# A change to a kernel

A Trainium2 kernel in raw Bass. Each change is traced through the code before it is run; then its result is given, and at the end why.

## The inputs

From the reference program:

~~~python
D_MODEL = 1024
BATCH = 1
SEQ = 256
DEPTH = 2
CONV_CH = 512
CONV_K = 3
GLA_HEADS = 4
GLA_DK = 64
GLA_DV = 128
GLA_KW = GLA_HEADS * GLA_DK
GLA_VW = GLA_HEADS * GLA_DV
GLA_RANK = 16
GLA_TAU = 16.0
GLA_CHUNK = 64
N_BRANCH = 2
IN_SIZES = (CONV_CH, CONV_CH, CONV_CH, GLA_KW, GLA_KW, GLA_VW, GLA_VW, GLA_RANK, D_MODEL, D_MODEL)
IN_COLS = 3 * CONV_CH + 2 * GLA_KW + 2 * GLA_VW + GLA_RANK + 2 * D_MODEL
D_FF = 2816
N_EXPERTS = 8
TOP_K = 2
D_FF_EXPERT = 3584
N_DENSE = (DEPTH + 1) // 2
N_MOE = DEPTH // 2
EPS = 1e-6
kernel_name = "hybrid_conv_gla_moe_block"
_drawn_inputs = setup_inputs
def setup_inputs(seed: int = 0) -> dict:
    key = jax.random.key(seed)
    ks = jax.random.split(key, 24)
    f32 = jnp.float32
    def nrm(k, shape, fan_in):
        return jax.random.normal(k, shape, f32) * (fan_in ** -0.5)
    def gain(k, shape):
        return 1.0 + 0.02 * jax.random.normal(k, shape, f32)
    return {
        "x": jax.random.normal(ks[0], (BATCH, SEQ, D_MODEL), f32),
        "ln1_g": gain(ks[1], (DEPTH, D_MODEL)),
        "w_in": nrm(ks[2], (DEPTH, D_MODEL, IN_COLS), D_MODEL),
        "w_a2": nrm(ks[3], (DEPTH, GLA_RANK, GLA_KW), GLA_RANK),
        "b_a": 0.1 * jax.random.normal(ks[4], (DEPTH, GLA_KW), f32),
        "conv_w": nrm(ks[5], (DEPTH, CONV_K, CONV_CH), CONV_K),
        "gla_norm_g": gain(ks[6], (DEPTH, GLA_DV)),
        "w_branch": nrm(ks[7], (DEPTH, N_BRANCH, CONV_CH, D_MODEL), CONV_CH),
        "w_out": nrm(ks[8], (DEPTH, D_MODEL, D_MODEL), D_MODEL),
        "ln2_g": gain(ks[9], (DEPTH, D_MODEL)),
        "ffn_w_gate": nrm(ks[10], (N_DENSE, D_MODEL, D_FF), D_MODEL),
        "ffn_w_up": nrm(ks[11], (N_DENSE, D_MODEL, D_FF), D_MODEL),
        "ffn_w_down": nrm(ks[12], (N_DENSE, D_FF, D_MODEL), D_FF),
        "w_router": nrm(ks[13], (N_MOE, D_MODEL, N_EXPERTS), D_MODEL),
        "moe_w_gate": nrm(ks[14], (N_MOE, N_EXPERTS, D_MODEL, D_FF_EXPERT), D_MODEL),
        "moe_w_up": nrm(ks[15], (N_MOE, N_EXPERTS, D_MODEL, D_FF_EXPERT), D_MODEL),
        "moe_w_down": nrm(ks[16], (N_MOE, N_EXPERTS, D_FF_EXPERT, D_MODEL), D_FF_EXPERT),
        "final_g": gain(ks[17], (D_MODEL,)),
    }
def setup_inputs(seed=0):
    import zlib
    import numpy as np
    out = dict(_drawn_inputs(seed))
    spreads = {}
    factors = {}
    for name, (base, spread) in spreads.items():
        noise = np.random.default_rng([zlib.crc32(name.encode()), seed]).standard_normal(out[name].shape)
        drawn = base * np.exp(spread * noise) if base else spread * noise
        out[name] = __import__('jax').numpy.asarray(drawn.astype(out[name].dtype))
    for name, factor in factors.items():
        out[name] = (out[name] * factor).astype(out[name].dtype)
    return out
~~~

## The kernel

This version passes the check below. Parts that the changes do not touch are left out, as marked.

~~~python
from contextlib import ExitStack
import numpy as np
import concourse.bass as bass
from concourse import mybir
F32 = mybir.dt.float32
# ... lines 6 to 11 stand in the diff
P = 128
D = 1024
SEQ = 256
TB = SEQ // P
KT = D // P
DEPTH = 2
# ... lines 18 to 22 left out
DV = 128
KW = HEADS * DK
VW = HEADS * DV
HP = HEADS // 2
RANK = 16
TAU = 16.0
L = 64
NCH = SEQ // L
FF = 2816
NE = 8
TOPK = 2
# ... lines 34 to 38 left out
PIECE = CHUNK // 2
R = 6
# ... lines 41 to 54 left out
MIX_PIECES = 2 * MIX_CHUNKS
UNIT_NAMES = (["alow"] + [w[0] for w in WIN[2:]] + [f"ya{n}" for n in range(4)] + [f"yb{n}" for n in range(4)]
              + [f"wo{n}" for n in range(4)])
UNIT = {name: n for n, name in enumerate(UNIT_NAMES)}
UNIT_BANK = {"v0": 4, "v1": 5, **{name: n % 4 for n, name in enumerate(UNIT_NAMES)}}
# ... lines 60 to 63 left out
FFN_PIECES = 6 * STEPS
# ... lines 65 to 69 left out
G_AT = [0, 2 * KT]
# ... lines 71 to 78 left out
SLOTS = 96
GROUPS = SLOTS // 32
LV = (SEQ - 1) // SLOTS
EXTRA = (SEQ * TOPK) // (SLOTS + 1)
MAX_ITEMS = NE + EXTRA
LAST = NE - 1
QUARTERS = 4
QW = D // QUARTERS
MIX_BASE = [0, MIX_PIECES + FFN_PIECES]
FFN_BASE = MIX_PIECES
MOE_BASE = 2 * MIX_PIECES + FFN_PIECES
# ... lines 90 to 99 left out
K_BASE = K_PW + HEADS
K_TRI, K_ONE, K_IOTA, K_RESET = (K_BASE + P * n for n in range(4))
# ... lines 102 to 108 stand in the diff
def constants():
    c = np.zeros((P, K_ALL), np.float32)
# ... lines 111 to 118 left out
        c[:, K_LVL + n * L:K_LVL + (n + 1) * L] = (j // (2 * m) == i // (2 * m)) & (i // m % 2 == 1) & (j // m % 2 == 0)
# ... lines 120 to 125 stand in the diff
    return c
def trunk(nc, x_d, ln1_d, w_in_d, w_al_d, w_a2_d, small_d, gla_g_d, w_br_d, w_out_d, ln2_d, fg_d, fu_d, fd_d,
          w_r_d, eg_d, eu_d, ed_d, fin_d, const_d, out_d):
    with ExitStack() as ctx:
        def sb(name, shape, dt=F32):
            return ctx.enter_context(nc.sbuf_tensor(name, shape, dt))
        def sem(name):
            return ctx.enter_context(nc.semaphore(name))
        bank = [ctx.enter_context(nc.psum_tensor(f"bank{n}", [P, 512], F32)) for n in range(8)]
        WORK = 16904
        mem = sb("mem", [P, R * CHUNK + WORK])
        def raw(slot, first=0, size=CHUNK):
# ... lines 138 to 142 left out
        const = sb("const", [P, K_END])
        x = sb("x", [P, TB, D])
        gain = sb("gain", [P, D])
        xt_hi = sb("xt_hi", [P, KT, SEQ], F32R)
        xt_lo = sb("xt_lo", [P, KT, SEQ], F32R)
        area = sb("area", [P, 5632], F32R)
        ya_hi, ya_lo = (area[:, n * 1024:(n + 1) * 1024].rearrange("p (b t) -> p b t", b=CB) for n in (0, 1))
        yb_hi, yb_lo = (area[:, n * 1024:(n + 1) * 1024].rearrange("p (b t) -> p b t", b=CB) for n in (2, 3))
# ... lines 151 to 157 stand in the diff
        FETCH_AT = KEY_AT + KEYS * SEQ // 2
        hn_rows = nc.dram_tensor("hn_rows", (SEQ * QUARTERS, QW), F32, kind="Internal").ap()
        y_rows = nc.dram_tensor("y_rows", (LAST * SLOTS, D), F32, kind="Internal").ap()
        key_cols = nc.dram_tensor("key_cols", (KEYS, SEQ), F16, kind="Internal").ap()
# ... lines 162 to 170 stand in the diff
            if len(shape) == 1:
                return flat
            names = "abcd"[:len(shape)]
            spec = f"p ({' '.join(names)}) -> p {' '.join(names)}"
            return flat.rearrange(spec, **dict(zip(names, shape)))
# ... lines 176 to 192 left out
        KEPT = WORK - 4096
        assert KEPT >= max(R * CHUNK, 12808)
        hn = carve(KEPT, TB, D)
        gate = carve(KEPT, 2, KT, SEQ)
# ... lines 197 to 203 stand in the diff
        key_rows = carve(KEY_AT, KEYS * SEQ // 2).bitcast(F16).rearrange("p (i t) -> p i t", i=KEYS)
        fetched = carve(FETCH_AT, GROUPS * QW)
# ... lines 206 to 223 left out
        rs = sb("rs", [P, TB])
        oss = sb("oss", [P, TB, HEADS])
        ors = sb("ors", [P, TB, HEADS])
        keys = sb("keys", [P, TB, MAX_ITEMS + 1])
        gates = sb("gates", [P, TB, MAX_ITEMS + 1])
        items = sb("items", [P, 1 + MAX_ITEMS], I32)
# ... lines 230 to 236 stand in the diff
        gain_in, gain_spread = sem("gain_in"), sem("gain_spread")
        al_in, al_hi, al_lo, al_full = (sem(n) for n in ("al_in", "al_hi", "al_lo", "al_full"))
        raw_in = [sem(f"raw_in{n}") for n in range(R)]
        moe_in = [sem(f"moe_in{n}") for n in range(RING)]
        half_used = sem("half_used")
        hi_done, lo_done, piece_used = sem("hi_done"), sem("lo_done"), sem("piece_used")
        turned = sem("turned")
        y_full = sem("y_full")
        x_new = sem("x_new")
        sq_done, hn_done = sem("sq_done"), sem("hn_done")
        sq_half, ms_done, rs_done, oms_done, ors_done = (
            sem(n) for n in ("sq_half", "ms_done", "rs_done", "oms_done", "ors_done"))
        th_done, tl_done = sem("th_done"), sem("tl_done")
# ... lines 250 to 252 left out
        q_done, k_done, v_done, xc_done, silu_done, gate_done, gs_done = (sem(n) for n in (
            "q_done", "k_done", "v_done", "xc_done", "silu_done", "gate_done", "gs_done"))
        eb_done, expo_done, exp_done, qk_done, kd_made, qi_done = (sem(n) for n in (
            "eb_done", "expo_done", "exp_done", "qk_done", "kd_made", "qi_done"))
        kdt_full, kdt_done, inc_full, st_done, sc_full, sc_done, o_full, o_sq, yb_done = (sem(n) for n in (
            "kdt_full", "kdt_done", "inc_full", "st_done", "sc_full", "sc_done", "o_full", "o_sq", "yb_done"))
        o_part = sem("o_part")
        gc_done, pa_done, pb_done = sem("gc_done"), sem("pa_done"), sem("pb_done")
        ya_made, ya_h, ya_l, yt_h, yt_l, mg_made, mg_h, mg_l = (sem(n) for n in (
            "ya_made", "ya_h", "ya_l", "yt_h", "yt_l", "mg_made", "mg_h", "mg_l"))
# ... lines 263 to 274 stand in the diff
        esg_done, ehf_done, eh_done = (sem(n) for n in ("esg_done", "ehf_done", "eh_done"))
        y_read, y_stored, picks_done, y_fetched, y_added = (sem(n) for n in (
            "y_read", "y_stored", "picks_done", "y_fetched", "y_added"))
        ey_h, ey_l, scat_full, scat_done = (sem(n) for n in (
            "ey_h", "ey_l", "scat_full", "scat_done"))
        stored = sem("stored")
        def turns(ap, parts=2):
            return ap.rearrange("p (b a) -> p a b", b=parts)
        def unturned(ap, blocks=1):
            return ap.rearrange("p (m a b) -> p m b a", m=blocks, b=2)
# ... lines 285 to 401 left out
        def _(act):
            cur = [0]
            chain = [0]
            def step(ins):
                chain[0] += 1
                ins.then_inc(act_step, 1)
                act.wait_ge(act_step, chain[0])
# ... lines 409 to 418 left out
            def until(q):
                while cur[0] < min(q, MOE_BASE):
                    n = cur[0]
                    split(n)
                    cur[0] += 1
# ... lines 424 to 426 left out
            def norm_squares(n, parts, done=0):
                for p in parts:
                    if n == 0:
                        act.wait_ge(x_in[p // 2], 16)
                    elif n < 4:
                        act.wait_ge(x_new, 4 * (n - 1) + p + 1)
# ... lines 433 to 439 stand in the diff
                    act.wait_ge(turned, NORM_TURNED[n] + m + 1)
                    kk, t = 4 * (m % 2), m // 2
                    nc.scalar.copy(xt_hi[:, kk:kk + 4, t * P:(t + 1) * P],
                                   bank[4 * (n % 2) + m][:, :].rearrange("p (k t) -> p k t", k=4)).then_inc(th_done, 1)
            for l in range(DEPTH):
# ... lines 445 to 519 left out
                for n in range(2):
                    after(22 + n)
                    for m in range(2):
# ... lines 523 to 528 stand in the diff
                norm_squares(2 * l + 1, (2,))
# ... lines 530 to 532 left out
                until(base + MIX_PIECES + H - 2)
# ... lines 534 to 541 stand in the diff
                            act.wait_ge(first_gate, 1)
                        else:
                            act.wait_ge(piece_used, q0 + 2)
                        nc.scalar.activation(halves(sg[:, 256 * t:256 * t + 256].unsqueeze(1)),
                                             unturned(bank[FIRST_BANK[t][0]][:, 0:256]), ACT.Silu).then_inc(first_sg, 1)
# ... lines 547 to 605 left out
        def _(dve):
            cur = [0]
            chain = [0]
            def step(ins):
                chain[0] += 1
                ins.then_inc(dve_step, 1)
                dve.wait_ge(dve_step, chain[0])
# ... lines 613 to 617 left out
            def until(q):
                while cur[0] < min(q, MOE_BASE):
                    n = cur[0]
                    split(n)
                    cur[0] += 1
# ... lines 623 to 625 left out
            def first_square(n, t):
                dve.wait_ge(sq_done, 4 * n + 2 * t + 1)
                nc.vector.tensor_scalar(ms[:, t:t + 1], ss[:, 2 * t:2 * t + 1], 1.0 / D, EPS, ALU.mult, ALU.add
                                        ).then_inc(sq_half, 1)
            def mean_square(n, t):
                dve.wait_ge(sq_half, 2 * n + t + 1)
                dve.wait_ge(sq_done, 4 * n + 2 * t + 2)
                nc.vector.scalar_tensor_tensor(out=ms[:, t:t + 1], in0=ss[:, 2 * t + 1:2 * t + 2], scalar=1.0 / D,
                                               in1=ms[:, t:t + 1], op0=ALU.mult, op1=ALU.add).then_inc(ms_done, 1)
            def scaled(n, p):
                t, cols = p // 2, slice(512 * (p % 2), 512 * (p % 2) + 512)
                if p % 2 == 0:
                    dve.wait_ge(rs_done, 2 * n + t + 1)
# ... lines 639 to 642 left out
                else:
# ... lines 644 to 659 stand in the diff
            def turned_low(n, m):
                dve.wait_ge(th_done, 4 * n + m + 1)
                kk, own_t = 4 * (m % 2), slice(m // 2 * P, (m // 2 + 1) * P)
                nc.vector.tensor_tensor(xt_lo[:, kk:kk + 4, own_t],
                                        bank[4 * (n % 2) + m][:, :].rearrange("p (k t) -> p k t", k=4),
                                        xt_hi[:, kk:kk + 4, own_t].bitcast(F32), ALU.subtract
                                        ).then_inc(tl_done, 1)
            def residual_add(p, src, n):
                t, cols = p // 2, slice(512 * (p % 2), 512 * (p % 2) + 512)
# ... lines 669 to 674 left out
            for l in range(DEPTH):
# ... lines 676 to 740 left out
                if l == 0:
                    dve.wait_ge(params_in, 48)
                for h in range(HP):
# ... lines 744 to 749 stand in the diff
                    after(6 + n)
                    src = full(l, f"gc{n}")
# ... lines 752 to 844 left out
                for n in range(2):
# ... lines 846 to 860 left out
                    for m in range(2):
                        kk = 4 * n + 2 * m
                        dve.wait_ge(mg_h, 4 * l + 2 * n + m + 1)
                        nc.vector.tensor_tensor(xt_lo[:, kk:kk + 2, :], gate[:, 1, kk:kk + 2, :],
                                                xt_hi[:, kk:kk + 2, :].bitcast(F32), ALU.subtract).then_inc(mg_l, 1)
                until(base + MIX_PIECES + H - 4)
                def add_mixer(p, l=l):
                    t, half = p // 2, p % 2
                    if t == 0:
                        dve.wait_ge(y_full, 3 * l + 1)
# ... lines 871 to 876 stand in the diff
                first_square(n, 0)
# ... lines 878 to 892 left out
                if l == 0:
                    until(base + MIX_PIECES + H)
                    def hidden(count, s, used):
                        dve.wait_ge(sg_done, count)
                        dve.wait_ge(piece_used, used)
                        nc.vector.tensor_tensor(hf[:, s, :], sg[:, :], bank[1][:, :], ALU.mult).then_inc(hf_done, 1)
                        dve.wait_ge(fh_h, count)
# ... lines 900 to 907 stand in the diff
                        if t == 0:
# ... lines 909 to 911 left out
                        cols = slice(256 * t, 256 * t + 256)
                        nc.vector.tensor_tensor(halves(hf[:, 0:1, cols]), halves(sg[:, cols].unsqueeze(1)),
                                                unturned(bank[FIRST_BANK[t][1]][:, 0:256]), ALU.mult).then_inc(first_hf, 1)
# ... lines 915 to 934 left out
            def r8(at):
# ... lines 936 to 977 stand in the diff
            step(nc.vector.tensor_tensor_scan(run, const[:, K_ONE:K_ONE + LV * NE], over, 0.0, ALU.mult, ALU.add))
            nc.vector.tensor_copy(fitems[:, 1:1 + NE], const[:, K_EID:K_EID + NE])
            nc.vector.tensor_scalar(fitems[:, 0:1], run[:, LV * NE - 1:LV * NE], float(NE), None, ALU.add)
            for n in range(EXTRA):
                ins = nc.vector.scalar_tensor_tensor(out=sel[:, n, :], in0=run, scalar=float(n + 1), in1=over,
# ... lines 983 to 988 stand in the diff
                                                  sel.rearrange("p n (v e) -> p (n v) e", e=NE),
# ... lines 990 to 996 left out
            for t in range(TB):
                ins = nc.vector.scalar_tensor_tensor(out=keys[:, t, NE:NE + EXTRA], in0=deep, scalar=-float(SLOTS),
                                                     in1=keys[:, t, NE:NE + EXTRA], op0=ALU.mult, op1=ALU.add)
# ... lines 1000 to 1006 stand in the diff
                    return key_rows[:, j, :]
                return key_rows[:, bass.ds(j, 1), :].rearrange("p m t -> p (m t)")
            def slot_rows(i):
# ... lines 1010 to 1013 left out
                dve.wait_ge(rows_sum, GROUPS * i + GROUPS)
# ... lines 1015 to 1035 left out
            def residual(n, count, i):
                t, half = n // 2, n % 2
                dve.wait_ge(scat_full, count + 1)
                for q in (2 * half, 2 * half + 1):
                    cols = slice(256 * q, 256 * q + 256)
# ... lines 1041 to 1050 stand in the diff
            step(nc.vector.tensor_tensor(p2, pex, p1, ALU.mult))
            for t in range(TB):
                ins = nc.vector.tensor_scalar(gates[:, t, 1:1 + NE], one1[:, t, :], p1[:, t:t + 1], None, ALU.mult)
            step(ins)
            for t in range(TB):
                ins = nc.vector.scalar_tensor_tensor(out=gates[:, t, 1:1 + NE], in0=one2[:, t, :], scalar=p2[:, t:t + 1],
# ... lines 1057 to 1063 stand in the diff
            step(nc.vector.tensor_scalar(held, keys[:, :, 0:NE], float(SLOTS), None, ALU.is_le))
            step(nc.vector.memset(held[:, :, LAST:NE], 0.0))
# ... lines 1066 to 1126 left out
        def _(pool):
            chain = [0]
            def step(ins):
                chain[0] += 1
                ins.then_inc(pool_step, 1)
                pool.wait_ge(pool_step, chain[0])
# ... lines 1133 to 1138 left out
            for l in range(DEPTH):
# ... lines 1140 to 1146 left out
                root(2 * l, (1,))
# ... lines 1148 to 1154 stand in the diff
                    for n, m in enumerate(LEVELS):
                        blk = b_h.rearrange("p (a s m) -> p a s m", s=2, m=m)
                        dst = exd[:, n, :].rearrange("p (a s m) -> p a s m", s=2, m=m)
# ... lines 1158 to 1228 left out
        def _(pe):
            def mm(out, lhs, rhs, first=False, last=False):
                return nc.tensor.matmul(out, lhs, rhs, start=first, stop=last, skip_group_check=True)
            def mm3(out, sta, mov, first=False, last=False):
                mm(out, sta[0], mov[0], first)
                mm(out, sta[0], mov[1])
                return mm(out, sta[1], mov[0], False, last)
# ... lines 1236 to 1240 left out
            def claim(l, name):
# ... lines 1242 to 1244 left out
                else:
# ... lines 1246 to 1256 stand in the diff
                    w = piece(q0 + half, counts[half])
                    w = pair(w, lambda a: a.rearrange("p (k n) -> p k n", k=4))
                    for k in range(4):
                        kk = 4 * half + k
                        if ready is not None and kk % 4 == 0:
                            pe.wait_ge(tl_done, ready + 3 + kk // 4)
# ... lines 1263 to 1278 left out
            def keep_warm(count, out=bank[7]):
                for _ in range(count):
                    mm(out[:, :], zeros[:, :], zeros[:, 0:1].to_broadcast([P, 512]), True, True)
# ... lines 1282 to 1308 left out
            for l in range(DEPTH):
# ... lines 1310 to 1466 left out
                        ins.then_inc(piece_used, 1)
# ... lines 1468 to 1487 stand in the diff
                    def first_pass(t, u):
                        for half in range(2):
                            pe.wait_ge(tl_done, 4 + 2 * t + half + 1)
# ... lines 1491 to 1554 left out
                    for t in range(TB):
                        for half in range(2):
                            for k in range(2):
                                ins = down_part(w[k], 0, k, t, half, k == 1)
                                if (t, half) == (1, 1):
# ... lines 1560 to 1597 stand in the diff
                for t in range(TB):
                    for ys in (ys_hi, ys_lo):
                        for g in range(GROUPS):
                            at = (g * TB + t) * P
                            for q in range(4):
                                rows = slice(32 * q, 32 * q + 32)
                                ins = mm(bank[4 + q][:, 256 * t:256 * t + 256], perm_t[rows, at:at + P],
# ... lines 1605 to 1623 stand in the diff
                    ins.then_inc(half_used, 1)
            def expert_down(i, s):
                for n in range(DOWN):
                    w = landed(i, D_AT[s] + n, PAIR * D).rearrange("p (c d) -> p c d", c=PAIR)
                    for c in range(PAIR):
                        first = s == 0 and n == 0 and c == 0
                        last = s == ESTEPS - 1 and n == DOWN - 1 and c == PAIR - 1
                        for g in range(GROUPS):
                            cols = slice(g % 2 * 256, (g % 2 + 1) * 256)
                            for q in range(4):
                                ins = mm(bank[6 + g // 2][32 * q:32 * q + 32, cols], eh[s][:, g, PAIR * n + c, :],
# ... lines 1635 to 1645 stand in the diff
                    ins.then_inc(keys_turned, 1)
# ... lines 1647 to 1652 left out
                for s in range(1, ESTEPS):
                    pe.wait_ge(esg_done, GROUPS * ESTEPS * i + GROUPS * s)
# ... lines 1655 to 1671 left out
def kernel(**inputs):
# ... lines 1673 to 1676 left out
    taps = a["conv_w"].transpose(0, 2, 1).reshape(DEPTH, CB, P, TAPS).transpose(0, 2, 1, 3).reshape(DEPTH, P, CB * TAPS)
# ... lines 1678 to 1685 stand in the diff
            ("fu", a["ffn_w_up"]), ("fd", a["ffn_w_down"]), ("w_r", w_router), ("eg", a["moe_w_gate"]),
# ... lines 1687 to 1693 left out
~~~

## The check

Each version is built for the chip and then run in the instruction-level simulator with its race detector on. The run must end, and the outputs must be finite and agree with the reference within bounds. A version can fail by a data race, a semaphore race, a deadlock, NaN or inf, wrong values, a read of memory that it has not written, or a refusal by the build. The simulator fills memory that was never written with NaN and refuses most reads of bytes that still belong to an earlier tile.

## Change 1, to the kernel above

~~~diff
--- before.py
+++ after.py
@@ -6,6 +6,7 @@
 F32R = mybir.dt.float32r
 I32 = mybir.dt.int32
 F16 = mybir.dt.float16
+BF16 = mybir.dt.bfloat16
 ALU = mybir.AluOpType
 ACT = mybir.ActivationFunctionType
 AX = mybir.AxisListType
@@ -102,7 +103,8 @@
 K_LVL = K_RESET + SEQ
 K_REV = K_LVL + (NL + 1) * L
 K_EID = K_REV + NE
-K_END = K_EID + NE
+K_LESS = K_EID + NE
+K_END = K_LESS + NE * NE
 K_ROW = K_END
 K_SLOT = K_ROW + SEQ
 K_ALL = K_SLOT + GROUPS
@@ -120,6 +122,8 @@
     c[:, K_LVL + NL * L:K_LVL + (NL + 1) * L] = j == i
     c[:, K_REV:K_REV + NE] = NE - np.arange(NE)[None, :]
     c[:, K_EID:K_EID + NE] = np.arange(NE)[None, :]
+    e = np.arange(NE)
+    c[:, K_LESS:K_LESS + NE * NE] = (e[None, :] < e[:, None]).reshape(1, -1)
     c[:, K_PW:K_PW + HEADS] = -0.5
     c[:, K_ROW:K_ROW + SEQ] = QUARTERS * np.arange(SEQ)[None, :] + a[:, None] // 32
     c[:, K_SLOT:K_SLOT + GROUPS] = 32 * np.arange(GROUPS)[None, :] + a[:, None] % 32 + 1
@@ -151,7 +155,6 @@
         fh_hi, fh_lo = (area[:, n * 1024:(n + 1) * 1024].rearrange("p (s k t) -> p s k t", s=2, k=2) for n in (0, 1))
         ys_hi, ys_lo = area[:, 0:768], area[:, 768:1536]
         perm_t = area[:, 1536:2304]
-        perm = area[:, 2304:2304 + TB * SLOTS].rearrange("p (b s) -> p b s", b=TB)
         KEYS = MAX_ITEMS + 1
         LATE = WORK_SLOTS * CHUNK + 768 + ESTEPS * GROUPS * BLOCKS * 32
         KEY_AT = LATE + SEQ // 2
@@ -162,9 +165,10 @@
         y_out, y_back = gain[:, 0:GROUPS * QW], area[:, 4608:4608 + D].bitcast(F32)
         al_both = area[:, 4096:4096 + DEPTH * KT * 2 * RANK].rearrange("p (l k r) -> p l k r", l=DEPTH, k=KT)
         zeros = sb("zeros", [P, P], F32R)
-        wr_hi = sb("wr_hi", [P, KT, NE], F32R)
-        wr_lo = sb("wr_lo", [P, KT, NE], F32R)
-        wr_raw = sb("wr_raw", [P, KT, NE])
+        wr_both = sb("wr_both", [P, KT, 2 * NE], F32R)
+        wr_raw = sb("wr_raw", [P, KT * NE + KT])
+        wr_gain = sb("wr_gain", [P, KT, NE])
+        tri_b, ones_b, mask_b = sb("tri_b", [P, P], BF16), sb("ones_b", [P, P], BF16), sb("mask_b", [P, TB, NE], BF16)
         def carve(at, *shape):
             n = int(np.prod(shape))
             flat = mem[:, R * CHUNK + at:R * CHUNK + at + n]
@@ -197,7 +201,8 @@
         sg = carve(KEPT + 2048, 512)
         hf = carve(KEPT + 2560, 2, 512)
         rt = carve(KEPT + 3584, 512)
-        lt = hf[0:NE, 0, 0:SEQ]
+        square_out = [carve(KEPT + 2560, 512), carve(KEPT + 3072, 512)]
+        perm = carve(KEPT + 2048, TB, SLOTS)
         ex = carve(WORK_SLOTS * CHUNK, GROUPS, KT, 32)
         eh = [carve(WORK_SLOTS * CHUNK + 768 + n * GROUPS * BLOCKS * 32, GROUPS, BLOCKS, 32) for n in range(ESTEPS)]
         key_line = carve(LATE, SEQ // 2)[0:KEYS, :].bitcast(F16)
@@ -230,7 +235,6 @@
         pick_row = sb("pick_row", [P, TOPK, TB], I32)
         pick_gate = sb("pick_gate", [P, TOPK, TB])
         ident = const[:, K_ID:K_ID + P]
-        ones = const[:, K_ONE:K_ONE + P]
         params_in = sem("params_in")
         base_in, mix_in = sem("base_in"), sem("mix_in")
         x_in = [sem("x_in0"), sem("x_in1")]
@@ -263,12 +267,12 @@
         first_gate, first_up, first_sg, first_hf, first_turned = (sem(n) for n in (
             "first_gate", "first_up", "first_sg", "first_hf", "first_turned"))
         sg_done, hf_done, fh_h, fh_l = (sem(n) for n in ("sg_done", "hf_done", "fh_h", "fh_l"))
-        wr_h, wr_l, lg_full, dif_done, pex_done, mask_done, rank_full, routed, init_done = (
-            sem(n) for n in ("wr_h", "wr_l", "lg_full", "dif_done", "pex_done", "mask_done",
+        wr_made, wr_h, wr_l, lg_full, dif_done, pex_done, mask_done, rank_full, routed, init_done = (
+            sem(n) for n in ("wr_made", "wr_h", "wr_l", "lg_full", "dif_done", "pex_done", "mask_done",
                              "rank_full", "routed", "init_done"))
-        rank_read, lt_done = sem("rank_read"), sem("lt_done")
-        perm_done, gather_full, ex_done, pt_done = (sem(n) for n in (
-            "perm_done", "gather_full", "ex_done", "pt_done"))
+        rank_read, counts_read = sem("rank_read"), sem("counts_read")
+        perm_done, gather_full, ex_part, ex_done, pt_done, lg_read = (sem(n) for n in (
+            "perm_done", "gather_full", "ex_part", "ex_done", "pt_done", "lg_read"))
         keys_turned, keys_copied = sem("keys_turned"), sem("keys_copied")
         hn_out, keys_out, keys_in, rows_sum, rows_done, fetch_in = (sem(n) for n in (
             "hn_out", "keys_out", "keys_in", "rows_sum", "rows_done", "fetch_in"))
@@ -433,7 +437,8 @@
                     else:
                         act.wait_ge(scat_done, done + p + 1)
                     cols = slice(512 * (p % 2), 512 * (p % 2) + 512)
-                    nc.scalar.activation(hn[:, p // 2, cols], x[:, p // 2, cols], ACT.Square,
+                    junk = square_out[p % 2] if n == 3 else hn[:, p // 2, cols]
+                    nc.scalar.activation(junk, x[:, p // 2, cols], ACT.Square,
                                          accum_out=ss[:, p:p + 1]).then_inc(sq_done, 1)
             def norm_transposed(n, parts):
                 for m in parts:
@@ -523,6 +528,14 @@
                         act.wait_ge(mg_made, 4 * l + 2 * n + m + 1)
                         kk = 4 * n + 2 * m
                         nc.scalar.copy(xt_hi[:, kk:kk + 2, :], gate[:, 1, kk:kk + 2, :]).then_inc(mg_h, 1)
+                if l == DEPTH - 1:
+                    until(MOE_BASE)
+                    norm_squares(3, (0, 1))
+                    norm_transposed(3, (0, 1))
+                    norm_squares(3, (2,))
+                    norm_transposed(3, (2, 3))
+                    norm_squares(3, (3,))
+                    continue
                 until(base + MIX_PIECES + H - 4)
                 norm_squares(2 * l + 1, (0, 1))
                 until(base + MIX_PIECES + H - 3)
@@ -534,8 +547,8 @@
                 norm_transposed(2 * l + 1, (2, 3))
                 until(base + MIX_PIECES + H)
                 if l == 0:
-                    act.wait_ge(params_in, 48)
-                    nc.scalar.copy(wr_hi[:, :, :], wr_raw[:, :, :]).then_inc(wr_h, 1)
+                    act.wait_ge(wr_made, 1)
+                    nc.scalar.copy(wr_both[:, :, 0:NE], wr_gain[:, :, :]).then_inc(wr_h, 1)
                     q0 = FFN_BASE
                     for t in range(TB):
                         if t == 0:
@@ -644,16 +657,6 @@
                     if p == 0:
                         dve.wait_ge(gain_in, 16 * (n + 1))
                     g = gain[:, cols]
-                if n == 3:
-                    for q in (2 * (p % 2), 2 * (p % 2) + 1):
-                        def quarter(ap, q=q):
-                            return ap.rearrange("p (j q r) -> p j q r", q=QUARTERS, r=32)[:, :, q, :]
-                        ins = nc.vector.scalar_tensor_tensor(
-                            out=hn[:, t, q * QW:(q + 1) * QW].rearrange("p (j r) -> p j r", r=32),
-                            in0=quarter(x[:, t, :]), scalar=rs[:, t:t + 1], in1=quarter(gain[:, :]),
-                            op0=ALU.mult, op1=ALU.mult)
-                    ins.then_inc(hn_done, 1)
-                    return
                 nc.vector.scalar_tensor_tensor(out=hn[:, t, cols], in0=x[:, t, cols], scalar=rs[:, t:t + 1],
                                                in1=g, op0=ALU.mult, op1=ALU.mult
                                                ).then_inc(hn_done, 1)
@@ -744,6 +747,12 @@
                     ins = nc.vector.tensor_tensor_scan(bb[:, h, :], const[:, K_RESET:K_RESET + SEQ], zz[:, h, :],
                                                        0.0, ALU.mult, ALU.add)
                 ins.then_inc(b_done, 1)
+                if l == 0:
+                    gain_of = wr_raw[:, KT * NE:KT * NE + KT]
+                    nc.vector.tensor_tensor(wr_gain[:, :, :], wr_raw[:, 0:KT * NE].rearrange("p (k e) -> p k e", k=KT),
+                                            gain_of.unsqueeze(2).to_broadcast([P, KT, NE]), ALU.mult).then_inc(wr_made, 1)
+                    nc.vector.tensor_copy(tri_b[:, :], const[:, K_TRI:K_TRI + P])
+                    nc.vector.tensor_copy(ones_b[:, :], const[:, K_ONE:K_ONE + P])
                 after(5)
                 step(nc.vector.memset(u[:, :, 0:2], 0.0))
                 for n in range(2):
@@ -871,6 +880,34 @@
                     else:
                         dve.wait_ge(piece_used, MIX_BASE[l] + MIX_PIECES - 2 + 2 * half)
                     residual_add(p, bank[UNIT_BANK[f"wo{2 * half + t}"]], 2 * l + 1)
+                if l == DEPTH - 1:
+                    def weighed(p):
+                        t, half = p // 2, p % 2
+                        if p == 0:
+                            dve.wait_ge(gain_in, 64)
+                        def quarters(ap):
+                            return ap.rearrange("p (j q r) -> p q j r", q=QUARTERS, r=32)
+                        cols = slice(512 * half, 512 * half + 512)
+                        dst = hn[:, t, :].rearrange("p (q j r) -> p q j r", q=QUARTERS, r=32)[:, :, 4 * half:4 * half + 4, :]
+                        return nc.vector.tensor_tensor(dst, quarters(x[:, t, cols]), quarters(gain[:, cols]), ALU.mult)
+                    until(MOE_BASE)
+                    add_mixer(0)
+                    add_mixer(1)
+                    first_square(3, 0)
+                    weighed(0)
+                    mean_square(3, 0)
+                    weighed(1)
+                    add_mixer(2)
+                    turned_low(3, 0)
+                    turned_low(3, 1)
+                    weighed(2)
+                    add_mixer(3)
+                    turned_low(3, 2)
+                    weighed(3)
+                    turned_low(3, 3)
+                    first_square(3, 1)
+                    mean_square(3, 1)
+                    continue
                 n = 2 * l + 1
                 add_mixer(0)
                 add_mixer(1)
@@ -900,8 +937,8 @@
                         nc.vector.tensor_tensor(fh_lo[:, s, :, :], hf[:, s, :].rearrange("p (k t) -> p k t", k=2),
                                                 fh_hi[:, s, :, :].bitcast(F32), ALU.subtract).then_inc(fh_l, 1)
                     dve.wait_ge(wr_h, 1)
-                    nc.vector.tensor_tensor(wr_lo[:, :, :], wr_raw[:, :, :], wr_hi[:, :, :].bitcast(F32), ALU.subtract
-                                            ).then_inc(wr_l, 1)
+                    nc.vector.tensor_tensor(wr_both[:, :, NE:2 * NE], wr_gain[:, :, :], wr_both[:, :, 0:NE].bitcast(F32),
+                                            ALU.subtract).then_inc(wr_l, 1)
                     q0 = FFN_BASE
                     for t in range(TB):
                         dve.wait_ge(first_sg, t + 1)
@@ -936,42 +973,49 @@
                 return rt[:, at:at + TB * NE].rearrange("p (b e) -> p b e", b=TB)
             lg, one1, one2, tmp = r8(0), r8(16), r8(32), r8(48)
             m1, m2, k1, pex, dif, p1, p2 = r2(68), r2(70), r2(72), r2(64), r2(66), r2(74), r2(76)
-            mask, over, run, cnt = r8(80), rt[:, 96:112], rt[:, 112:128], rt[:, 128:136]
+            scratch, over, run, cnt = r8(80), rt[:, 96:112], rt[:, 112:128], rt[:, 128:136]
             sel = rt[:, 136:136 + EXTRA * LV * NE].rearrange("p (n e) -> p n e", n=EXTRA)
             fitems = rt[:, 216:216 + 1 + MAX_ITEMS]
             deep = rt[:, 232:232 + EXTRA]
             prod = rt[:, 240:240 + 3 * EXTRA * LV * NE].rearrange("p (m n e) -> p m n e", m=3, n=EXTRA)
             rev = const[:, K_REV:K_REV + NE]
             dve.wait_ge(lg_full, 1)
-            nc.vector.tensor_copy(lt.rearrange("p (b a) -> p b a", b=2), unturned(bank[0][0:NE, 0:SEQ])[:, 0, :, :]
-                                  ).then_inc(lt_done, 1)
-            dve.wait_ge(lg_full, 2)
-            step(nc.vector.tensor_copy(lg, bank[1][:, 0:TB * NE].rearrange("p (b e) -> p b e", b=TB)))
-            def pick(logits, best, one):
-                step(nc.vector.tensor_reduce(best, logits, AX.X, ALU.max))
-                for t in range(TB):
-                    ins = nc.vector.scalar_tensor_tensor(out=tmp[:, t, :], in0=logits[:, t, :], scalar=best[:, t:t + 1],
-                                                         in1=rev, op0=ALU.is_equal, op1=ALU.mult)
-                step(ins)
-                step(nc.vector.tensor_reduce(k1, tmp, AX.X, ALU.max))
-                for t in range(TB):
-                    ins = nc.vector.tensor_scalar(one[:, t, :], rev, k1[:, t:t + 1], None, ALU.is_equal)
-                step(ins)
-            pick(lg, m1, one1)
-            step(nc.vector.scalar_tensor_tensor(out=lg, in0=one1, scalar=-3.0e38, in1=lg, op0=ALU.mult, op1=ALU.add))
-            pick(lg, m2, one2)
-            nc.vector.tensor_tensor(dif, m2, m1, ALU.subtract).then_inc(dif_done, 1)
-            nc.vector.tensor_tensor(mask, one1, one2, ALU.add).then_inc(mask_done, 1)
+            two = bank[3][:, 0:TB * 2 * NE].rearrange("p (b m e) -> p b m e", b=TB, m=2)
+            nc.vector.tensor_copy(tmp, two[:, :, 1, :]).then_inc(lg_read, 1)
+            dve.wait_ge(lg_read, 1)
+            step(nc.vector.tensor_tensor(lg, two[:, :, 0, :], tmp, ALU.add))
+            beats = tmp
+            above = rt[:, 256:256 + TB * NE * NE]
+            level = rt[:, 384:384 + TB * NE * NE]
+            def pairs(ap):
+                return ap.rearrange("p (b e f) -> p b e f", b=TB, e=NE)
+            def rival():
+                return lg.unsqueeze(2).to_broadcast([P, TB, NE, NE])
+            def own_logit():
+                return lg.unsqueeze(3).to_broadcast([P, TB, NE, NE])
+            nc.vector.tensor_tensor(pairs(above), rival(), own_logit(), ALU.is_gt)
+            step(nc.vector.tensor_tensor(pairs(level), rival(), own_logit(), ALU.is_ge))
+            less = const[:, K_LESS:K_LESS + NE * NE].bitcast(I32)
+            step(nc.vector.copy_predicated(above.rearrange("p (b m) -> p b m", b=TB),
+                                           less.unsqueeze(1).to_broadcast([P, TB, NE * NE]),
+                                           level.rearrange("p (b m) -> p b m", b=TB)))
+            step(nc.vector.tensor_reduce(beats, pairs(above), AX.X, ALU.add))
+            nc.vector.tensor_scalar(mask_b[:, :, :], beats, float(TOPK), None, ALU.is_lt).then_inc(mask_done, 1)
             dve.wait_ge(rank_full, 1)
-            step(nc.vector.tensor_copy(cnt, bank[5][:, TB * NE:TB * NE + NE]))
+            dve.wait_ge(mask_done, 1)
             nc.vector.scalar_tensor_tensor(out=keys[:, :, 0:NE],
                                            in0=bank[5][:, 0:TB * NE].rearrange("p (b e) -> p b e", b=TB),
-                                           scalar=1.0, in1=mask, op0=ALU.add, op1=ALU.mult).then_inc(rank_read, 1)
+                                           scalar=1.0, in1=mask_b[:, :, :], op0=ALU.add, op1=ALU.mult).then_inc(rank_read, 1)
             dve.wait_ge(rank_read, 1)
             for t in range(TB):
-                ins = nc.vector.tensor_scalar(perm[:, t, :], const[:, K_IOTA:K_IOTA + SLOTS], keys[:, t, 0:1], None,
-                                              ALU.is_equal)
+                dve.wait_ge(rs_done, 2 * 3 + t + 1)
+                ins = nc.vector.tensor_scalar(perm[:, t, :], const[:, K_IOTA:K_IOTA + SLOTS], keys[:, t, 0:1],
+                                              rs[:, t:t + 1], ALU.is_equal, ALU.mult)
             ins.then_inc(perm_done, 1)
+            step(nc.vector.tensor_copy(cnt, bank[5][:, TB * NE:TB * NE + NE]))
+            dve.sem_inc(counts_read, 1)
+            nc.vector.tensor_scalar(one1, beats, 0.0, None, ALU.is_equal)
+            step(nc.vector.tensor_scalar(one2, beats, 1.0, None, ALU.is_equal))
             for v in range(LV):
                 ins = nc.vector.tensor_scalar(over[:, v * NE:(v + 1) * NE], cnt, float(SLOTS * (v + 1)), None, ALU.is_gt)
             step(ins)
@@ -983,6 +1027,12 @@
                                                      op0=ALU.is_equal, op1=ALU.mult)
             step(ins)
             step(nc.vector.tensor_reduce(deep, sel[:, :, NE:LV * NE], AX.X, ALU.add))
+            ex_flat = ex.rearrange("p g k s -> p (g k s)")
+            for g in range(GROUPS):
+                dve.wait_ge(gather_full, g + 1)
+                nc.vector.transpose(ex_flat[:, g * QW:(g + 1) * QW], bank[g][:, 0:QW]).then_inc(ex_part, 1)
+            dve.wait_ge(ex_part, GROUPS)
+            dve.sem_inc(ex_done, 1)
             def picked(pairs):
                 for n, (src, _) in enumerate(pairs):
                     ins = nc.vector.tensor_tensor(prod[:, n, :, :].rearrange("p n (v e) -> p (n v) e", e=NE),
@@ -1000,7 +1050,6 @@
             step(ins)
             step(nc.vector.tensor_scalar(keys[:, :, NE:NE + EXTRA], keys[:, :, NE:NE + EXTRA], -float(SLOTS), None, ALU.add))
             nc.vector.tensor_copy(items[:, :], fitems).then_inc(routed, 1)
-            ex_flat = ex.rearrange("p g k s -> p (g k s)")
             def keys_of(j):
                 dve.wait_ge(keys_in, 32)
                 if isinstance(j, int):
@@ -1041,10 +1090,14 @@
                     ins = nc.vector.scalar_tensor_tensor(out=x[:, t, cols], in0=bank[4 + q][:, 256 * t:256 * t + 256], scalar=gates[:, t, i],
                                                          in1=x[:, t, cols], op0=ALU.mult, op1=ALU.add)
                 ins.then_inc(scat_done, 1)
-            dve.wait_ge(gather_full, 1)
-            nc.vector.transpose(ex_flat[:, 0:512], bank[0][:, :])
-            dve.wait_ge(gather_full, 2)
-            nc.vector.transpose(ex_flat[:, 512:768], bank[1][:, 0:256]).then_inc(ex_done, 1)
+            for t in range(TB):
+                nc.vector.tensor_scalar(hn[:, t, :], hn[:, t, :], rs[:, t:t + 1], None, ALU.mult).then_inc(hn_done, 2)
+            step(nc.vector.tensor_tensor(tmp, one1, lg, ALU.mult))
+            step(nc.vector.tensor_reduce(m1, tmp, AX.X, ALU.add))
+            step(nc.vector.tensor_tensor(tmp, one2, lg, ALU.mult))
+            step(nc.vector.tensor_reduce(m2, tmp, AX.X, ALU.add))
+            step(nc.vector.tensor_tensor(dif, m2, m1, ALU.subtract))
+            nc.vector.tensor_tensor(dif, dif, rs[:, :], ALU.mult).then_inc(dif_done, 1)
             dve.wait_ge(pex_done, 1)
             step(nc.vector.tensor_scalar(p1, pex, 1.0, None, ALU.add))
             step(nc.vector.reciprocal(p1, p1))
@@ -1057,7 +1110,7 @@
                                                      in1=gates[:, t, 1:1 + NE], op0=ALU.mult, op1=ALU.add)
             step(ins)
             picked([(gates[:, t, 1:1 + NE], gates[:, t, 1 + NE:1 + NE + EXTRA]) for t in range(TB)])
-            place_of, held, own_place = lg, mask, tmp
+            place_of, held, own_place = lg, scratch, tmp
             for t in range(TB):
                 nc.vector.scalar_tensor_tensor(out=place_of[:, t, :], in0=const[:, K_EID:K_EID + NE], scalar=float(SLOTS),
                                                in1=keys[:, t, 0:NE], op0=ALU.mult, op1=ALU.add)
@@ -1148,7 +1201,7 @@
                 if l == 0:
                     nc.gpsimd.dma_start(const[:, K_BASE:K_END], const_d[:, K_BASE:K_END]).then_inc(params_in, 16)
                     nc.gpsimd.dma_start(glag[:, :, :], gla_g_d.partition_broadcast(P)).then_inc(params_in, 16)
-                    nc.gpsimd.dma_start(wr_raw.rearrange("p k e -> p (k e)"), w_r_d[:, :]).then_inc(params_in, 16)
+                    nc.gpsimd.dma_start(wr_raw[:, :], w_r_d[:, :]).then_inc(params_in, 16)
                 for h in range(HP):
                     pool.wait_ge(b_done, l + 1)
                     b_h = bb[:, h, :]
@@ -1246,11 +1299,16 @@
                     pe.wait_ge(tl_done, 8 * l + n + 1)
                 return bank[n % 4]
             def transposes(n, t, j):
-                pe.wait_ge(hn_done, 4 * n + 2 * t + j + 1)
+                if n < 3:
+                    pe.wait_ge(hn_done, 4 * n + 2 * t + j + 1)
+                    src = hn
+                else:
+                    pe.wait_ge(x_new, 4 * 2 + 2 * t + j + 1)
+                    src = x
                 for k in range(4):
                     kk = 4 * j + k
                     ins = nc.tensor.transpose(bank[4 * (n % 2) + 2 * t + j][:, k * P:(k + 1) * P],
-                                              hn[:, t, kk * P:(kk + 1) * P], ident)
+                                              src[:, t, kk * P:(kk + 1) * P], ident)
                 ins.then_inc(turned, 1)
             def channels(out, q0, blocks=2, counts=(None, None), ready=None):
                 for half in range(2):
@@ -1468,20 +1526,20 @@
                 for t in range(TB):
                     for half in range(2):
                         for s in range(2):
-                            if (t, half, s) == (1, 1, 1):
+                            if l < DEPTH - 1 and (t, half, s) == (1, 1, 1):
                                 transposes(2 * l + 1, 0, 0)
+                            if l == DEPTH - 1 and (t, half, s) == (1, 1, 0):
+                                transposes(3, 0, 0)
+                                transposes(3, 0, 1)
+                            if l == DEPTH - 1 and (t, half, s) == (1, 1, 1):
+                                transposes(3, 1, 0)
                             ins = out_piece(1, half, s, t)
                             if t == TB - 1:
                                 ins.then_inc(piece_used, 1)
                     if t == 0:
                         ins.then_inc(y_full, 1)
-                transposes(2 * l + 1, 0, 1)
-                if l:
-                    keep_warm(8, bank[UNIT_BANK["wo0"]])
-                    transposes(2 * l + 1, 1, 0)
-                    transposes(2 * l + 1, 1, 1)
-                    keep_warm(4, bank[UNIT_BANK["wo0"]])
-                else:
+                if l == 0:
+                    transposes(1, 0, 1)
                     keep_warm(3, bank[UNIT_BANK["wo2"]])
                 if l == 0:
                     q0 = FFN_BASE
@@ -1560,38 +1618,33 @@
                                     ins.then_inc(piece_used, 1)
                             if (t, half) in ((0, 1), (1, 0)):
                                 ins.then_inc(y_full, 1)
+            def logits(t, half):
+                pe.wait_ge(tl_done, 12 + 2 * t + half + 1)
+                for kk in range(4 * half, 4 * half + 4):
+                    own_t = slice(t * P, (t + 1) * P)
+                    mm(bank[3][:, 2 * NE * t:2 * NE * t + 2 * NE], xt_hi[:, kk, own_t], wr_both[:, kk, :], kk == 0 and t == 0)
+                    ins = mm(bank[3][:, 2 * NE * t:2 * NE * t + NE], xt_lo[:, kk, own_t], wr_both[:, kk, 0:NE], False,
+                             kk == KT - 1 and t == TB - 1)
+                return ins
             pe.wait_ge(wr_l, 1)
-            for k in range(KT):
-                if k % 4 == 0:
-                    pe.wait_ge(tl_done, 12 + 3 + k // 4)
-                ins = mm3(bank[0][0:NE, 0:SEQ], (wr_hi[:, k, :], wr_lo[:, k, :]),
-                          (turns(xt_hi[:, k, :]), turns(xt_lo[:, k, :])),
-                          k == 0, k == KT - 1)
-            ins.then_inc(lg_full, 1)
-            pe.wait_ge(lt_done, 1)
-            for t in range(TB):
-                ins = nc.tensor.transpose(bank[1][:, t * NE:(t + 1) * NE], lt[:, t * P:(t + 1) * P], ident[0:NE, 0:NE])
-            ins.then_inc(lg_full, 1)
-            keep_warm(12)
+            logits(0, 0)
+            transposes(3, 1, 1)
+            logits(0, 1)
+            logits(1, 0)
+            logits(1, 1).then_inc(lg_full, 1)
+            keep_warm(6, bank[4])
             pe.wait_ge(mask_done, 1)
-            masks = rt[:, 80:96].rearrange("p (b e) -> p b e", b=TB)
-            tri = const[:, K_TRI:K_TRI + P]
-            nc.tensor.matmul(bank[5][:, 0:NE], tri, masks[:, 0, :], start=True, stop=True)
-            nc.tensor.matmul(bank[5][:, NE:2 * NE], tri, masks[:, 1, :], start=True, stop=False)
-            nc.tensor.matmul(bank[5][:, NE:2 * NE], ones, masks[:, 0, :], start=False, stop=True)
-            nc.tensor.matmul(bank[5][:, 2 * NE:3 * NE], ones, masks[:, 0, :], start=True, stop=False)
-            nc.tensor.matmul(bank[5][:, 2 * NE:3 * NE], ones, masks[:, 1, :], start=False, stop=True
-                             ).then_inc(rank_full, 1)
+            mm(bank[5][:, 0:2 * NE], tri_b[:, :], mask_b.rearrange("p b e -> p (b e)"), True)
+            mm(bank[5][:, NE:3 * NE], ones_b[:, :], mask_b[:, 0:1, :].to_broadcast([P, 2, NE]))
+            mm(bank[5][:, 2 * NE:3 * NE], ones_b[:, :], mask_b[:, 1, :], False, True).then_inc(rank_full, 1)
+            keep_warm(2, bank[4])
             def gather():
                 for g in range(GROUPS):
-                    cols = slice(g % 2 * 256, (g % 2 + 1) * 256)
                     for t in range(TB):
                         for q in range(4):
-                            ins = mm(bank[g // 2][32 * q:32 * q + 32, cols],
-                                     perm[:, t, 32 * g:32 * g + 32].bitcast(F32), hn[:, t, q * QW:(q + 1) * QW],
-                                     t == 0 and g % 2 == 0, t == TB - 1)
-                    if g:
-                        ins.then_inc(gather_full, 1)
+                            ins = mm(bank[g][32 * q:32 * q + 32, 0:QW], perm[:, t, 32 * g:32 * g + 32],
+                                     hn[:, t, q * QW:(q + 1) * QW], t == 0, t == TB - 1)
+                    ins.then_inc(gather_full, 1)
             def scatter(count):
                 pe.wait_ge(pt_done, count)
                 pe.wait_ge(ey_l, count)
@@ -1605,19 +1658,18 @@
                                          ys[rows, 256 * g:256 * g + 256],
                                          t == 0 and ys is ys_hi and g == 0, ys is ys_lo and g == GROUPS - 1)
                 ins.then_inc(scat_full, 1)
-            pe.wait_ge(rank_full, 1)
-            pe.wait_ge(rank_read, 1)
-            keep_warm(4)
             pe.wait_ge(perm_done, 1)
             gather()
             def landed(i, n, size):
                 slot, count = place(i, n)
                 pe.wait_ge(moe_in[slot], count)
                 return ring_slot(slot, size)
-            def wide_unit(i, first_bank, at, ks):
+            def wide_unit(i, first_bank, at, ks, turned_groups=False):
                 for kk in ks:
                     w = landed(i, at + kk, WIDTH).rearrange("p (n q r) -> p n q r", n=DOWN, q=4)
                     for g in range(GROUPS):
+                        if turned_groups and kk == 0:
+                            pe.wait_ge(ex_part, g + 1)
                         for q in range(4):
                             ins = mm(bank[first_bank + g][32 * q:32 * q + 32, 0:BLOCKS * 32], ex[:, g, kk, :],
                                      w[:, :, q, :], kk == 0, kk == KT - 1)
@@ -1635,11 +1687,12 @@
                                          w[:, c, q * 256:(q + 1) * 256], first and g % 2 == 0, last)
                     ins.then_inc(half_used, 1)
             def item(i, first=False):
-                pe.wait_ge(ex_done, i + 1)
                 if not first:
+                    pe.wait_ge(ex_done, i + 1)
                     pe.wait_ge(ehf_done, GROUPS * ESTEPS * i)
-                wide_unit(i, 0, G_AT[0], range(3))
+                wide_unit(i, 0, G_AT[0], range(3), first)
                 if first:
+                    pe.wait_ge(counts_read, 1)
                     pe.wait_ge(routed, 1)
                     for t in range(TB):
                         ins = nc.tensor.transpose(bank[3][0:KEYS, t * P:(t + 1) * P], keys[:, t, :], ident)
@@ -1678,8 +1731,8 @@
     bias = a["b_a"].reshape(DEPTH, HP, P).transpose(0, 2, 1)
     small = np.concatenate([taps, bias], axis=2)
     w_al = a["w_in"][:, :, C_AL:C_AL + RANK].reshape(DEPTH, KT, P, RANK).transpose(2, 0, 1, 3).reshape(P, -1)
-    by_quarter = a["w_router"].reshape(a["w_router"].shape[0], KT, QUARTERS, 32, NE).transpose(0, 2, 1, 3, 4)
-    w_router = np.ascontiguousarray(by_quarter[0].reshape(KT, P, NE).transpose(1, 0, 2).reshape(P, -1))
+    w_router = a["w_router"][0].reshape(KT, P, NE).transpose(1, 0, 2).reshape(P, -1)
+    w_router = np.ascontiguousarray(np.concatenate([w_router, a["ln2_g"][DEPTH - 1].reshape(KT, P).T], axis=1))
     feed = [("x", a["x"]), ("ln1", a["ln1_g"]), ("w_in", a["w_in"]), ("w_al", np.ascontiguousarray(w_al)), ("w_a2", a["w_a2"]),
             ("small", np.ascontiguousarray(small.transpose(1, 0, 2).reshape(P, -1))), ("gla_g", a["gla_norm_g"]),
             ("w_br", a["w_branch"]), ("w_out", a["w_out"]), ("ln2", a["ln2_g"]), ("fg", a["ffn_w_gate"]),
~~~

### Trace

1. The diff in order:
 - BF16 name; `K_LESS` adds 64 columns to `const`.
 - `perm` leaves `area` for `carve(KEPT + 2048, TB, SLOTS)`; `lt` and `ones` go.
 - New `wr_both`, `wr_raw` (72 columns), `wr_gain`, `tri_b`, `ones_b`, `mask_b`, `square_out`.
 - Semaphores `wr_made`, `counts_read`, `ex_part`, `lg_read` come; `lt_done` goes.
 - ACT: layer 1 gets its own norm order; Square junk goes to `square_out`.
 - DVE: router weights times gain; `weighed`; new layer 1 order; routing by pair comparison; `perm` scaled by `rs`; ex transposes earlier; `hn` scaled late with `hn_done` +2.
 - Pool: `wr_raw` load. PE: norm 3 transposes `x`; logits in bank 3; bf16 ranks in bank 5; gather in banks 0 to 2; `ex_part` waits.
 - Host: router rows in natural order, with the gain appended.

2. Router weights. Row kk*128+p of the router goes to `wr_raw[p, kk*8+e]`, and `x` is transposed from `kk * P:(kk + 1) * P`, so rows match. The gain is `ln2_g[1]`, 8 columns at 64..71. DVE has passed `params_in >= 48` before the multiply and before reading `K_TRI`, `K_ONE`. The load `K_BASE:K_END` covers `K_LESS`. ACT waits `wr_made`, DVE waits `wr_h`, PE waits `wr_l`: each byte has its writer first.

3. Can the layer 1 order deadlock? PE ends t=0 and raises `y_full` to 4; DVE adds parts 0 and 1 (`x_new` 9, 10). At (1,1,0) PE transposes these. ACT squares 0 and 1 (`sq_done` 13, 14), so `first_square` and `mean_square` pass. `add_mixer(2)` needs `piece_used` MOE_BASE-2, reached after (1,0,1), which PE has passed. That gives `x_new` 11 for `transposes(3, 1, 0)`. `add_mixer(3)` needs MOE_BASE, from the last out piece. `logits(0, 0)` needs `tl_done` 13, issued before `add_mixer(3)`; `transposes(3, 1, 1)` then needs `x_new` 12. ACT copies m=3, squares part 3, and DVE finishes with `sq_done` 15 and 16. No cycle. `until(MOE_BASE)` needs all last four pieces split, which the t=0 pass needed too.

4. Does ACT overwrite `xt_hi` under PE's output product? m=0,1 write t=0 columns, whose readers ended before `y_full`. m=2 writes kk 0..3 of t=1 after `transposes(3, 1, 0)`, yet PE still issues `out_piece(1, 1, 1, 1)`. Its body is left out. The mixer releases `xt_hi` by pairs `kk = 4 * n + 2 * m`, and a piece of 1024 words holds two kk of 512 columns, so first argument 1 with s=1 reads kk 6,7 in the consistent reading. These are disjoint from 0..3. m=3 covers 4..7 and comes after `x_new` 12, behind that piece's completion.

5. Do the logits hit a bank still being read? Bank 3 is opened at `tl_done` 13, before `add_mixer(3)` is ordered. Which `wo` unit owns bank 3? `IN_COLS` in 256-wide units gives 20 names; `WIN[2:]` leaves 18, so wo0 has index 27 and bank 3, wo1 0, wo2 1, wo3 2. WIN itself is unseen. `add_mixer(0)` reads wo0 and precedes `turned_low(3, 0)`; on this reading the bank is free.

6. Flags in bank 3. Only kk=0, t=0 starts. By the Trainium skill's PSUM page a start clears the bits of the whole bank, so columns 16..31 are overwritten first and then added to. hi·hi and lo·hi fall in columns 0..7 of each t, hi·lo in 8..15, and DVE adds the halves with one PSUM input. Sound.

7. Ranks in bank 5: columns 0..15 get tri·m0, tri·m1; columns 8..23 add ones·m0 to t=1 and open the count; columns 16..23 add ones·m1. 0 and 1 are exact in bf16. Bank 5 held transpose m=1, read before `tl_done` 14. `keep_warm` into bank 4 follows `tl_done` 16. The count is read late, but bank 5 is rewritten only after PE's `counts_read` wait, whose increment follows a `step` wait.

8. Pair comparison: `rival` broadcasts lg[f], `own_logit` lg[e]; f<e takes is_ge, so the lower index wins ties. `less` as int32 has 1.0's nonzero bits. `beats` 0 and 1 give `one1`, `one2`. Scratch: `above` 256..383 and `level` 384..511 fit `rt`; `prod` 240..479 starts after the stepped reduce. `tmp` is reused only after both reads of `beats`. Row operands of the DVE comparisons are SBUF.

9. Does unscaled x preserve the result? `rs` is positive, so order holds; `dif` is multiplied by `rs`; `perm` carries `rs[:, t:t + 1]` after `rs_done` 7 and 8. `hn` is x·gain in quarters: dst (q, j 4·half.., r) against source (j, q, r), 4 by 4 by 32 each. Later `hn` is scaled in place after `gather_full` 3, so PE's reads are over; `hn_done` goes 14, 16, as t-wise waits would need.

10. Overlaps in `mem`. `gate` is KEPT..KEPT+4095. `square_out` at +2560..3583 hits `gate[:, 1]`, kk 2..5; its readers, the ACT copy and DVE subtraction, precede `y_full` and so `x_new` 9. `perm` +2048..2239 and `rt` +3584 are disjoint from it. Parts 0 and 2 share `square_out[0]`: DVE waits `sq_done` 13 and 14 before `x_new` 11, so the second write is ordered.

11. Gather: bank g, all quadrants, start at t=0. Banks 0, 1, 2 had wo1, wo2, wo3, read before `perm_done`. DVE transposes bank g's 256 columns into `ex_flat` g·256 and raises `ex_part`. PE waits `ex_part` g+1 at kk=0 before both reading group g and overwriting bank g. Item 1 waits `ex_done` 2, the first increment now coming from `sem_inc` after `ex_part` 3. The keys transpose in bank 3 follows `routed`.

12. Space grows by 256 bytes in `const`, 288 in the router tensors and 544 in the bf16 tiles, 1088 in all; the total cannot be formed from the printed declarations.

13. Every traced suspicion closes. The riskiest access is the early copy into `xt_hi` for m=2 beside the last output piece, held apart by kk 0..3 against 6,7; the other is the first logits in bank 3, closed by `add_mixer(0)` coming before `turned_low(3, 0)`. Both lean on left-out definitions that the printed pieces support. The forecast is a pass, with a race as the remaining risk.

Verdict before the run: it passes the check (chance of passing: 77 in 100).

### Result

The version failed with a data race.

~~~text
RaceCondition: Single-core race (core 0)
READ(x) without proper synchronization with prior op WRITE(x) which is DVE instruction #485, but this READ is only synchronized with DVE instructions through #481.
Prior Instruction I-2922 : DVE TensorTensor wait:S[piece_used]>=176 out=[dt.float32@x_set+1024:[[2048, 128], [1, 512]]] in=[dt.float32@x_set+1024:[[2048, 128], [1, 512]], dt.float32@bank0_set:[[512, 128], [1, 2], [2, 256]]] op=AluOpType.add  update:S[x_new]++1
Current Instruction I-2927 : DVE TensorTensor out=[dt.float32@mem_set+26120:[[29192, 128], [256, 4], [1, 128]]] in=[dt.float32@x_set+1024:[[2048, 128], [32, 4], [128, 4], [1, 32]], dt.float32@gain_set:[[1024, 128], [32, 4], [128, 4], [1, 32]]] op=AluOpType.mult 
~~~

## Trying a fix

The message pairs two DVE instructions. The earlier, I-2922 (#485), adds `bank0` into 512 words of `x` from 1024 and raises `x_new`: `add_mixer(2)`. The later, I-2927, reads those words with `gain` and writes `mem`: `weighed(2)`. The read is ordered only behind DVE #481. Between them stand `turned_low(3, 0)` and `turned_low(3, 1)`, whose `th_done` waits lead back to `x_new` 9 and 10, not to 11. DVE program order alone does not make the written words visible. The change set this off by adding `weighed` with no wait on `x_new`. `weighed(3)` has the same gap: `turned_low(3, 2)` reaches only 11, and it needs 12. Parts 0 and 1 are covered through `sq_done`. A wait on `8 + p + 1` inside `weighed` serves all four calls.

~~~diff
--- before.py
+++ after.py
@@ -886,4 +886,5 @@
                         if p == 0:
                             dve.wait_ge(gain_in, 64)
+                        dve.wait_ge(x_new, 4 * 2 + p + 1)
                         def quarters(ap):
                             return ap.rearrange("p (j q r) -> p q j r", q=QUARTERS, r=32)
~~~

Each `weighed(p)` now waits for the `x_new` count that its own `add_mixer(p)` raises, the same count that `transposes` uses. That increment is always issued earlier on DVE, so no deadlock arises. At `weighed(0)` the uncounted increment to 10 follows the counted one on the same engine, so it is no semaphore race. No space is added. The remaining risk is a later fault hidden so far, such as the early `xt_hi` copy or a left-out wait. Chance of passing: 77 in 100.

The patched version passed the check.

The run confirms the cause: with the `x_new` wait the check finds no race, here or later; the version was not run on a chip. The patch cures the fault for the check. At `weighed(0)` and `weighed(1)` the wait adds no order, since `sq_done` 13 and 14 imply it.

## Why change 1 failed

The check wants a wait that implies the producer's completion even when writer and reader share the DVE queue. Before the change the block removed from `scaled` ran behind `rs_done` 7 and 8, and each of these implied both adds of its t, if `rs_done` follows `ms_done`; the lines that raise `rs_done` are left out.

The Trainium skill's Vector engine page says that DRAIN does not make a same-engine read-after-write safe, but it measured that one intervening DVE op removes the staleness. Two intervene for part 2 and one for part 3.

On a chip. Only the checker objects to this; by the code and the pages no harm to the result on a chip follows (not run).

The trace in hindsight. No step tested the read of `x` in `weighed`. Step 9 checked only its shapes ("dst (q, j 4·half.., r) against source (j, q, r)"), and step 3 asked whether the waits could deadlock. DVE program order was silently taken as enough between each late add and its product.

The printed code showed the contrast: for parts 2 and 3 the waits on the squares come only after `weighed(3)`. The diff also removed a block that stood behind an `rs_done` wait, and the trace did not ask what that wait had ordered.

Step 13's "Every traced suspicion closes" therefore left this pair out. Its two riskiest accesses, the early `xt_hi` copy and the first logits in bank 3, raised no objection in the run of the patched version.

To carry over. When a change takes away the wait that stood between a write and a later read of the same bytes on one DVE queue, find for each part another wait that implies the write's completion; the check does not take program order for one. Waits that cover parts 0 and 1 need not cover 2 and 3.
